# A change to a kernel

A Trainium2 kernel in Tile. Each change is traced through the code before it is run; then its result is given, and at the end why.

## The inputs

From the reference program:

~~~python
D_MODEL = 1024
BATCH = 1
SEQ = 256
DEPTH = 2
A_HEADS = 4
A_DK = 128
A_DV = 128
CONV_K = 4
B_HEADS = 4
B_DK = 128
B_DV = 128
CHUNK = 64
C_HEADS = 16
C_KV_HEADS = 4
C_GROUP = C_HEADS // C_KV_HEADS
C_HD = 64
WINDOW = 128
ROPE_THETA = 10000.0
D_FF = 4 * D_MODEL
PLE_DIM = 256
EPS = 1e-6
N_EVEN = (DEPTH + 1) // 2
N_ODD = DEPTH // 2
A_QK = A_HEADS * A_DK
A_V = A_HEADS * A_DV
B_QK = B_HEADS * B_DK
B_V = B_HEADS * B_DV
A_CONV_CH = 2 * A_QK + A_V
A_COLS = 2 * A_QK + A_V + 2 * A_HEADS + A_V
B_COLS = 2 * B_QK + B_V + 2 * B_HEADS + B_V
IN_COLS = A_COLS + B_COLS
MIX_AB = A_V + B_V
C_Q = C_HEADS * C_HD
C_KV = C_KV_HEADS * C_HD
C_COLS = C_Q + 2 * C_KV
F32 = jnp.float32
MEM_LEN = 256
N_HEADS_GROUP = 4
HEAD_DIM = 64
GROUP_WIDTH = N_HEADS_GROUP * HEAD_DIM
N_GROUPS = 5
MIX_WIDTH = N_GROUPS * GROUP_WIDTH
MLA_Q_RANK = 192
MLA_KV_RANK = 128
MLA_NOPE_DIM = 64
MLA_ROPE_DIM = 32
MLA_QK_DIM = MLA_NOPE_DIM + MLA_ROPE_DIM
DIFF_QK_DIM = HEAD_DIM // 2
MOBA_TOPK = 3
def setup_inputs(seed=0):
    out = dict(first_inputs(seed))
    for name, value in second_inputs(seed + 1).items():
        if name != "x":
            out[name + "_2"] = value
    return out
def setup_inputs(seed=0):
    import zlib
    import numpy as np
    out = dict(_drawn_inputs(seed))
    spreads = {}
    factors = {'i_bias_b': 64.0,
     'attn_norm_2': 3.189,
     'mem_norm_2': 8.0,
     'mla_cq_norm_2': 8.0,
     'mla_ckv_norm_2': 8.0,
     'mla_q_norm_2': 8.0,
     'mla_k_norm_2': 8.0,
     'fox_q_norm_2': 8.0,
     'fox_k_norm_2': 8.0,
     'moba_q_norm_2': 8.0,
     'moba_k_norm_2': 8.0,
     'diff_lambda_2': 5.048,
     'diff_q_norm_2': 8.0,
     'diff_k_norm_2': 8.0,
     'diff_sub_norm_2': 6.961,
     'mem_q_norm_2': 8.0,
     'mem_k_norm_2': 8.0,
     'ffn_conv_b_2': 8.0}
    for name, (base, spread) in spreads.items():
        noise = np.random.default_rng([zlib.crc32(name.encode()), seed]).standard_normal(out[name].shape)
        drawn = base * np.exp(spread * noise) if base else spread * noise
        out[name] = jnp.asarray(drawn.astype(out[name].dtype))
    for name, factor in factors.items():
        out[name] = (out[name] * factor).astype(out[name].dtype)
    return out
~~~

## The kernel

This version passes the check below. Parts that the changes do not touch are left out, as marked.

~~~python
import math
from contextlib import ExitStack
import numpy as np
import concourse.bass as bass
import concourse.tile as tile
from concourse import mybir
from concourse._compat import with_exitstack
F32 = mybir.dt.float32
F32R = mybir.dt.float32r
BF16 = mybir.dt.bfloat16
I32 = mybir.dt.int32
AF = mybir.ActivationFunctionType
OP = mybir.AluOpType
AX = mybir.AxisListType.X
P = 128
D = 1024
EPS = 1e-6
NEG = -1e30
NRAW = 2
NHL = 4
NW2 = 32
NGB = 3
NSM = 64
PARTS = 4
SLACK = 2
AHEAD = 3000
COLS = {}
ROWS = {}
def _put(table, name, width):
    at = sum(w for _, w in table.values())
    table[name] = (at, width)
# ... lines 32 to 41 left out
NCOLS = sum(w for _, w in COLS.values())
_put(ROWS, "freq", 60)
_put(ROWS, "sinks", 16)
for _l in range(2):
    _put(ROWS, f"lam{_l}", 128)
    _put(ROWS, f"sub{_l}", 64)
    _put(ROWS, f"gcq{_l}", 192)
# ... lines 49 to 54 left out
NROWS = sum(w for _, w in ROWS.values())
CF = {}
for _n, _w in (("ident", 128), ("ones", 128), ("triu", 128), ("oneh", 65)):
    _put(CF, _n, _w)
NCF = sum(w for _, w in CF.values())
CB = {}
for _n, _w in (("ident", 128), ("m0", 512), ("m1", 512), ("mc", 512), ("mt", 512), ("mb", 384), ("inv", 7 * 128)):
    _put(CB, _n, _w)
NCB = sum(w for _, w in CB.values())
def _constants():
# ... lines 65 to 69 left out
    def setf(name, v):
        at, w = CF[name]
        f[:, at : at + w] = v
# ... lines 73 to 78 left out
        same = (row // (2 * b)) == (col // (2 * b))
# ... lines 80 to 87 left out
    def setb(name, v):
        at, w = CB[name]
        b[:, at : at + w] = v
    setb("ident", np.eye(P))
    setb("m0", np.tile(tri, (1, 4)))
# ... lines 93 to 97 left out
    setb("mt", np.tile(trit, (1, 4)))
# ... lines 99 to 101 left out
def _tpack(w):
    c = w.shape[1]
    return w.reshape(8, P, c // 256, 256).transpose(2, 1, 0, 3).reshape(c // 256, P, 2048)
def _npack(w, n, kpb):
    k, c = w.shape
    kb = k // P // kpb
    return w.reshape(kb, kpb, P, c // n, n).transpose(3, 0, 2, 1, 4).reshape((c // n) * kb, P, kpb * n)
def layout(x):
    f32 = np.float32
    A = {}
# ... lines 112 to 140 left out
        A[f"wm{l}"] = np.concatenate([uq, x["mla_w_ukv_2"][l]], 1)[None]
        A[f"wk{l}"] = _npack(x["mem_w_kv_2"][l], 512, 4)
        A[f"wo{l}"] = _npack(x["w_o_2"][l], 1024, 2)
        A[f"fg{l}"] = _tpack(x["ffn_w_gate_2"][l])
        A[f"fu{l}"] = _tpack(x["ffn_w_up_2"][l])
        A[f"fd{l}"] = _npack(x["ffn_w_down_2"][l], 1024, 2)
    ng = x["norm_gains"]
    rows = [ng[l, i] for l in range(2) for i in range(4)]
    rows += [x[n][l] for n in ("attn_norm_2", "ffn_norm_2", "mem_norm_2") for l in range(2)]
    rows += [np.concatenate([np.tile(x["norm_a"][0], 4), x["norm_b"][0].reshape(-1)]),
             x["b_qkv_c"][0][:1024], np.concatenate([x["b_qkv_c"][0][1024:], np.zeros(512, f32)]), x["b_o_c"][0]]
    A["gb"] = np.broadcast_to(np.stack(rows, 0)[:, None, :], (len(rows), P, D))
    cols = np.zeros((P, NCOLS), f32)
    def setc(name, v):
        at, wd = COLS[name]
        cols[: v.shape[0], at : at + wd] = v.reshape(v.shape[0], wd)
    setc("conv", x["conv_a"][0].reshape(4, 12, P).transpose(2, 1, 0).reshape(P, 48))
    gb = np.zeros((P, 1), f32)
    gs = np.ones((P, 1), f32)
    for q, b in ((0, x["dt_bias"][0]), (1, x["f_bias_b"][0]), (3, x["i_bias_b"][0])):
        gb[32 * q : 32 * q + 4, 0] = b
    gs[32:64] = -1.0
    al = np.zeros((P, 1), f32)
    al[0:4, 0] = x["a_log"][0]
    setc("gbias", gb)
    setc("gsgn", gs)
    setc("alog", al)
    one = np.ones(64, f32)
    def setk(name, g, n):
        if COLS[name][1] == 1:
            return setc(name, np.tile(g, n))
        z = np.zeros((n, g.size, n), f32)
        for i in range(n):
            z[i, :, i] = g
        setc(name, z.reshape(P, n))
    setk("half", one, 2)
    for l in range(2):
        setc(f"mla_q{l}", np.concatenate([one[:32], x["mla_q_norm_2"][l][32:]]))
        setc(f"mla_k{l}", np.concatenate([one[:32], x["mla_k_norm_2"][l][32:]]))
        for s in ("q", "k"):
            setc(f"fox_{s}{l}", np.concatenate([x[f"fox_{s}_norm_2"][l], one[:1]]))
            m = np.concatenate([one[:16], x[f"moba_{s}_norm_2"][l][16:]])
            setk(f"moba_{s}{l}", m, 2)
            d = np.concatenate([one[:8], x[f"diff_{s}_norm_2"][l][8:]])
            setk(f"diff_{s}{l}", d, 4)
            setk(f"mem_{s}{l}", x[f"mem_{s}_norm_2"][l], 2)
        cw = np.concatenate([x["ffn_conv_w_2"][l], x["ffn_conv_b_2"][l][None]], 0)
        setc(f"fconv{l}", cw.reshape(4, 22, P).transpose(2, 1, 0).reshape(P, 88))
    A["cols"] = cols
    r = np.zeros((NROWS,), f32)
    def setr(name, v):
        at, wd = ROWS[name]
        r[at : at + wd] = v
    fr = [f32(10000.0) ** (-np.arange(32, dtype=f32) / f32(32))]
    for rot in (32, 16, 8):
        fr.append(f32(500000.0) ** (-np.arange(0, rot, 2, dtype=f32) / f32(rot)))
    setr("freq", np.concatenate(fr))
    setr("sinks", x["sinks_c"][0])
    for l in range(2):
        setr(f"lam{l}", x["diff_lambda_2"][l].reshape(-1))
        setr(f"sub{l}", x["diff_sub_norm_2"][l])
        setr(f"gcq{l}", x["mla_cq_norm_2"][l])
        setr(f"gckv{l}", x["mla_ckv_norm_2"][l])
        setr(f"foxb{l}", x["fox_b_f_2"][l])
        for n, wd in (("mla", 32), ("moba", 16), ("diff", 8)):
            for s in ("q", "k"):
                g = x[f"{n}_{s}_norm_2"][l][:wd]
                setr(f"rg_{n}_{s}{l}", g)
                setr(f"rs_{n}_{s}{l}", np.concatenate([g[wd // 2 :], g[: wd // 2]]))
    A["rows"] = np.broadcast_to(r[None], (P, NROWS))
    A["cf"], A["cb"] = _constants()
    return {k: np.ascontiguousarray(v) for k, v in A.items()}
class Op:
    __slots__ = ("eng", "call", "args", "kwargs", "cost", "lag", "preds", "succs", "tiles", "table", "rank", "done")
def _size(ap):
    n = 1
    for s in ap.shape[1:]:
        n *= s
    return n
class Recorder:
    TABLES = {AF.Ln: 1, AF.Sin: 2, AF.Silu: 3}
    LAG = {"pe": {"pe": 0, "act": 197, "dve": 196, "pool": 197, "sp": 1300},
           "act": {"pe": 271, "act": 160, "dve": 142, "pool": 155, "sp": 1300},
           "dve": {"pe": 270, "act": 128, "dve": 127, "pool": 155, "sp": 1300},
           "pool": {"pe": 200, "act": 90, "dve": 69, "pool": 97, "sp": 1300},
           "sp": dict.fromkeys(("pe", "act", "dve", "pool", "sp"), 1600)}
    def __init__(self, nc):
        self.engines = {"pe": nc.tensor, "act": nc.scalar, "dve": nc.vector, "pool": nc.gpsimd, "sp": nc.sync}
        self.ops, self.pools, self.tile_pool, self.seen = [], {}, {}, {}
    def engine(self, name):
        rec = self
        class Engine:
            def __getattr__(self, call):
                return lambda *a, **k: rec.note(name, call, a, k)
        return Engine()
    def new(self, pool, bufs, tile):
        self.pools[pool] = bufs
        self.tile_pool[tile.name] = pool
        return tile
    def box(self, x):
        ap = x if isinstance(x, bass.AP) else x[:, :]
        if ap.space == bass.MemoryType.DRAM:
            return None
        if ap.space == bass.MemoryType.PSUM:
            return ap.name, 0, P, 0, 1
        steps = ap.ap
        row = 1
        for s in ap.tensor.shape[1:]:
            row *= s
        p0, f0 = divmod(ap.offset, row)
        return ap.name, p0, p0 + steps[0][1], f0, f0 + sum((n - 1) * s for s, n in steps[1:]) + 1
    def note(self, eng, call, args, kwargs):
        op = Op()
        op.eng, op.call, op.args, op.kwargs = eng, call, args, kwargs
        op.preds, op.succs, op.tiles = {}, [], []
        op.table = self.TABLES.get(args[2], 0) if call == "activation" and args[2] != AF.Copy else None
        isap = lambda x: hasattr(x, "tensor") or hasattr(x, "tag_meta")
        outs = [kwargs[k] for k in ("out", "accum_out") if k in kwargs and isap(kwargs[k])]
        ins = [v for k, v in kwargs.items() if k not in ("out", "accum_out") and isap(v)]
        rest = [a for a in args if isap(a)]
        if "out" not in kwargs:
            outs.append(rest.pop(0))
        op.cost, op.lag = self.price(op, outs[-1], rest + ins), self.LAG[eng]
        i = len(self.ops)
        for x, write in [(x, False) for x in rest + ins] + [(x, True) for x in outs]:
            b = self.box(x)
            if b is not None:
                self.touch(i, op, b, write)
        self.ops.append(op)
    def touch(self, i, op, b, write):
        name = b[0]
        if name not in self.seen:
            self.seen[name] = ([], [])
        if name not in op.tiles and name in self.tile_pool:
            op.tiles.append(name)
        reads, writes = self.seen[name]
        def meet(o):
            return o[1] < b[2] and b[1] < o[2] and o[3] < b[4] and b[3] < o[4]
        for j, o in writes + reads if write else writes:
            if j != i and meet(o):
                op.preds[j] = True
        if write:
            def kept(o):
                return not (b[1] <= o[1] and o[2] <= b[2] and b[3] <= o[3] and o[4] <= b[4])
            reads[:] = [(j, o) for j, o in reads if kept(o) or j == i]
            writes[:] = [(j, o) for j, o in writes if kept(o)]
            writes.append((i, b))
        else:
            reads.append((i, b))
    def price(self, op, out, ins):
        n = _size(ins[0] if op.call == "tensor_reduce" else out)
        per_row = sum(x.shape[-1] == 1 and len(x.shape) == 2 for x in ins[1:]) if n > 1 else 0
        psum = any(x.space == bass.MemoryType.PSUM for x in ins)
        if op.eng == "pe":
            if op.call == "transpose":
                return 107
            return 0.417 * _size(ins[1]) * (1 if ins[1].dtype in (F32R, BF16) else 4)
        if op.eng == "act":
            return n / 1.2 + (51 if psum else 93) + 93 * (per_row + ("accum_out" in op.kwargs))
        if op.eng == "dve":
            single = op.call in ("tensor_scalar", "tensor_copy") and not psum
            rate = 6.25 if op.call == "reciprocal" else 0.52 if single else 1.04
            return 69 + rate * n + 61 * per_row * (op.call != "tensor_tensor")
        if op.eng == "pool":
            return 38 + 0.82 * n if op.call == "memset" else 170 + 2.5 * n + 66 * per_row
        return 50 + P * 4 * n / 360.0
    def order(self):
        ops = self.ops
        n = len(ops)
        for i, op in enumerate(ops):
            for j in op.preds:
                ops[j].succs.append(i)
        for op in reversed(ops):
            op.rank = op.cost + max((ops[j].rank + op.lag[ops[j].eng] for j in op.succs), default=0.0)
        first, last = {}, {}
        for i, op in enumerate(ops):
            for t in op.tiles:
                first.setdefault(t, i)
                last[t] = i
        left = {}
        for op in ops:
            for t in op.tiles:
                left[t] = left.get(t, 0) + 1
        use = {p: np.zeros(n + 1, np.int32) for p in self.pools}
        pool = self.tile_pool
        for t in first:
            use[pool[t]][first[t] : last[t] + 1] += 1
        for p, u in use.items():
            assert u.max() <= self.pools[p], (p, int(u.max()), self.pools[p])
        slots = {p: [0.0] * b for p, b in self.pools.items()}
        wait = [len(op.preds) for op in ops]
        ready_at = [0.0] * n
        free = {e: 0.0 for e in self.engines}
        table, taken = 0, set()
        avail = {e: [] for e in self.engines}
        for i, op in enumerate(ops):
            if not wait[i]:
                avail[op.eng].append(i)
        p0, gone, out = 0, [False] * n, []
        while len(out) < n:
            best = None
            for e, cand in avail.items():
                pick = None
                limit = p0 + AHEAD
                for i in cand:
                    if i > limit:
                        continue
                    op = ops[i]
                    at = max(free[e], ready_at[i])
                    if pick is not None and at > pick[0] and at > pick[3]:
                        continue
                    ok = True
                    for t in op.tiles:
                        if t not in taken:
                            p = pool[t]
                            if first[t] > p0 and use[p][p0 : first[t]].max() >= self.pools[p]:
                                ok = False
                                break
                            at = max(at, min(slots[p]))
                    if not ok:
                        continue
                    key = (max(at, free[e]), -op.rank)
                    if pick is None or key < pick[1]:
                        pick = (at, key, i, free[e])
                if pick is not None and (best is None or pick[0] < best[0]):
                    best = (pick[0], pick[2])
            at, i = best
            op = ops[i]
            cost = op.cost
            if op.table is not None and op.table != table:
                cost += 1300
                table = op.table
            end = at + cost
            free[op.eng] = end
            avail[op.eng].remove(i)
            gone[i] = True
            out.append((at, i))
            for t in op.tiles:
                p = pool[t]
                if t not in taken:
                    taken.add(t)
                    slots[p].remove(min(slots[p]))
                    use[p][p0 : first[t]] += 1
                left[t] -= 1
                if not left[t]:
                    slots[p].append(end + 150)
                    use[p][p0 : last[t] + 1] -= 1
            for j in op.succs:
                ready_at[j] = max(ready_at[j], end + op.lag[ops[j].eng])
                wait[j] -= 1
                if not wait[j]:
                    avail[ops[j].eng].append(j)
            while p0 < n and gone[p0]:
                p0 += 1
        self.total, self.starts = max(free.values()), {i: at for at, i in out}
        return [i for _, i in out]
    def issue(self):
        for i in self.order():
            op = self.ops[i]
            getattr(self.engines[op.eng], op.call)(*op.args, **op.kwargs)
class Loom:
    def __init__(self):
        self.chains, self.finished, self.busy = [], set(), False
    def spawn(self, chain, key=None):
        self.chains.append((chain, key))
        self.step()
    def step(self):
        if self.busy:
            return
        self.busy = moved = True
        while moved:
            moved = False
            for c in list(self.chains):
                if c not in self.chains:
                    continue
                while True:
                    x = next(c[0], self)
                    if x is Loom:
                        break
                    moved = True
                    if x is self:
                        self.chains.remove(c)
                        self.finished.add(c[1])
                        break
        self.busy = False
    def join(self, *keys):
        self.step()
        assert all(k in self.finished for k in keys), keys
    def drain(self):
        self.step()
        assert not self.chains, [c[1] for c in self.chains]
    def until(self, ready, *keys):
        while not all(k in ready for k in keys):
            yield Loom
@with_exitstack
def program(ctx, tc, A, out, dbg=None):
    nc = tc.nc
    rec = Recorder(nc)
    act, dve, pe, sp, pool = (rec.engine(n) for n in ("act", "dve", "pe", "sp", "pool"))
    uid = [0]
    loom = Loom()
    cpool = ctx.enter_context(tc.tile_pool(name="cpool", bufs=1))
    rawp = ctx.enter_context(tc.tile_pool(name="rawp", bufs=NRAW))
    hlp = ctx.enter_context(tc.tile_pool(name="hlp", bufs=NHL))
    w2p = ctx.enter_context(tc.tile_pool(name="w2p", bufs=NW2))
    gbp = ctx.enter_context(tc.tile_pool(name="gbp", bufs=NGB))
    smp = ctx.enter_context(tc.tile_pool(name="smp", bufs=NSM))
    psp = ctx.enter_context(tc.tile_pool(name="psp", bufs=8, space=bass.MemoryType.PSUM))
    def nm(s):
        uid[0] += 1
        return f"{s}{uid[0]}"
    def w2(a=None, dt=F32):
        t = rec.new("w2", NW2 - SLACK, w2p.tile([P, 512], dt, tag="w2", name=nm("w")))
        return t.rearrange("p (a b) -> p a b", a=a) if a else t[:, :]
    def small(w=32):
        t = rec.new("sm", NSM - SLACK, smp.tile([P, 32], F32, tag="sm", name=nm("s")))
        return t[:, :w]
    def acc():
        return rec.new("ps", 8, psp.tile([P, 512], F32, tag="ps", name=nm("ps")))[:, :]
    def wk(a=None):
        t = acc()
        return t.rearrange("p (a b) -> p a b", a=a) if a else t
    def f(ap):
        return ap.bitcast(F32)
    def fold(ap, a):
        return ap.rearrange("p (a b) -> p a b", a=a)
    def flat(ap):
        return ap.rearrange("p a b -> p (a b)")
    def bc(ap, n):
        s = list(ap.shape)
        return ap.unsqueeze(len(s)).to_broadcast(s + [n])
    def bm(ap, n):
        s = list(ap.shape)
        return ap.unsqueeze(1).to_broadcast([s[0], n] + s[1:])
    def ts(t):
        return slice(t * P, (t + 1) * P)
    def halves(ap):
        return [ap[:, 0:512], ap[:, 512:1024]]
    def dump(name, ap):
        if dbg is not None and name in dbg:
            sp.dma_start(out=dbg[name], in_=ap)
    def dumph(n):
        for t in range(2):
            dump(f"{n}_{t}", h[t])
    cf = cpool.tile([P, NCF], F32, name="cf")
    cb = cpool.tile([P, NCB], BF16, name="cb")
    cols = cpool.tile([P, NCOLS], F32, name="cols")
    rows = cpool.tile([P, NROWS], F32, name="rows")
    pos = cpool.tile([P, 4], I32, name="pos")
    h = [cpool.tile([P, D], F32, name=f"h{t}") for t in range(2)]
    aTh = cpool.tile([P, 8, 256], F32R, name="aTh")
    aTl = cpool.tile([P, 8, 256], F32R, name="aTl")
    def gain(i):
        t = rec.new("gb", NGB, gbp.tile([P, D], F32, tag="gb", name=nm("gb")))
        sp.dma_start(out=t, in_=A["gb"][i])
        return t
    def cfv(n):
        at, w = CF[n]
        return cf[:, at : at + w]
    def cbv(n):
        at, w = CB[n]
        return cb[:, at : at + w]
    def col(n, i=0):
        at, w = COLS[n]
        return cols[:, at + i : at + i + 1]
    def rowv(n):
        at, w = ROWS[n]
        return rows[:, at : at + w]
    ident = cfv("ident")
    identb = cbv("ident")
    def pick(row):
        return ident[:, row : row + 1].to_broadcast([P, P])
    def block(name, i, k, w):
        n = k * w
        raw = rec.new("raw", NRAW, rawp.tile([P, 2048], F32, tag="raw", name=nm("raw")))
        sp.dma_start(out=raw[:, :n], in_=A[name][i])
        hi = rec.new("hi", NHL, hlp.tile([P, 2048], F32R, tag="hi", name=nm("hi")))
        lo = rec.new("lo", NHL, hlp.tile([P, 2048], F32R, tag="lo", name=nm("lo")))
        for j in range(PARTS):
            c = slice(j * n // PARTS, (j + 1) * n // PARTS)
            act.activation(hi[:, c], raw[:, c], AF.Copy)
            dve.tensor_tensor(lo[:, c], raw[:, c], f(hi[:, c]), op=OP.subtract)
        return fold(hi[:, :n], k), fold(lo[:, :n], k)
    def split_into(hi, lo, src):
        act.activation(hi, src, AF.Copy)
        dve.tensor_tensor(lo, src, f(hi), op=OP.subtract)
    def tmm(bank, hi, lo, n=2):
        for j in range(n):
            c = ts(j)
            o = bank[:, j, :]
            for k in range(8):
                pe.matmul(o, hi[:, k, c], aTh[:, k, :], start=(k == 0), stop=False)
                pe.matmul(o, hi[:, k, c], aTl[:, k, :], start=False, stop=False)
                pe.matmul(o, lo[:, k, c], aTh[:, k, :], start=False, stop=(k == 7))
                if k % 4 == 3:
                    loom.step()
    def nmm(banks, a, hi, lo, first, last, n=512):
        for i, b in enumerate(banks):
            pe.matmul(b[:, :n], a[0], hi[:, i * n : (i + 1) * n], start=first, stop=False)
        for i, b in enumerate(banks):
            pe.matmul(b[:, :n], a[0], lo[:, i * n : (i + 1) * n], start=False, stop=False)
        for i, b in enumerate(banks):
            pe.matmul(b[:, :n], a[1], hi[:, i * n : (i + 1) * n], start=False, stop=last)
    def lagged(n, lag):
        return [x for i in range(n + lag) for x in ((i, 0), (i - lag, 1)) if 0 <= x[0] < n]
    def tail_lagged(n, tail):
        s = [(i, t) for i in range(n - tail) for t in range(2)]
        return s + [(i, t) for t in range(2) for i in range(n - tail, n)]
    def stream(name, items, acts, kpb, halves_, n, seq, done, before=None):
# ... lines 550 to 555 left out
        banks, live = {}, {}
# ... lines 557 to 573 left out
    def a_T(t, k):
        return aTh[:, k, ts(t)], aTl[:, k, ts(t)]
    def rsqrt_of(x, w, eng, buf=None):
        new = (lambda: small(w)[: x.shape[0]]) if buf is None else (lambda: buf()[: x.shape[0], :w])
        z, t, q = new(), new(), new()
        dve.tensor_scalar(z.bitcast(I32), x.bitcast(I32), -0.5, 1597463007.0, op0=OP.mult, op1=OP.add)
        c = 3.0 / 8.0
        def xzz():
            if w == 1:
                eng.tensor_scalar(t, z, z, x, op0=OP.mult, op1=OP.mult)
            else:
                eng.tensor_tensor(t, z, z, op=OP.mult)
                eng.tensor_tensor(t, t, x, op=OP.mult)
        def addmul(o, a, s, b):
            if w == 1:
                eng.tensor_scalar(o, a, s, b, op0=OP.add, op1=OP.mult)
            elif eng is dve:
                eng.scalar_tensor_tensor(o, a, s, b, op0=OP.add, op1=OP.mult)
            else:
                p = new()
                eng.tensor_scalar(p, a, s, None, op0=OP.add)
                eng.tensor_tensor(o, p, b, op=OP.mult)
# ... lines 596 to 602 left out
    def rsq(ms, w=1, eng=None):
        x = small(w)
        dve.tensor_scalar(x, ms, EPS, None, op0=OP.add)
        return rsqrt_of(x, w, eng or pool)
    def meansq(srcs, d):
        s = small(len(srcs))
        for i, a in enumerate(srcs):
            act.activation(w2()[:, : a.shape[-1]], a, AF.Square, scale=d ** -0.5, accum_out=s[:, i : i + 1])
        if len(srcs) == 1:
            return s
        o = small(1)
        dve.tensor_tensor(o, s[:, 0:1], s[:, 1:2], op=OP.add)
        return o
    def transposes(srcs):
        b = wk(4)
        for i, s in enumerate(srcs):
            pe.transpose(b[: s.shape[-1], i, :], s, ident)
        return b
    def to_aT(t, q, src):
        b = transposes([src[:, ts(i)] for i in range(4)])
        split_into(aTh[:, 4 * q : 4 * q + 4, ts(t)], aTl[:, 4 * q : 4 * q + 4, ts(t)], b)
    def pair_T(src):
        b = transposes([src[:, ts(i)] for i in range(2)])
        d = w2(4, F32R)
        split_into(d[:, 0:2, :], d[:, 2:4, :], b[:, 0:2, :])
        return lambda j: (d[:, j, :], d[:, 2 + j, :])
    def four_T(src):
        b = transposes([src[:, ts(i)] for i in range(4)])
        hi, lo = w2(4, F32R), w2(4, F32R)
        split_into(hi, lo, b)
        return lambda j: (hi[:, j, :], lo[:, j, :])
    def scaled_T(t, g, r):
        xs = [w2(), w2()]
        for q in range(2):
            dve.tensor_tensor(xs[q], halves(h[t])[q], halves(g)[q], op=OP.mult)
        yield
        for q in range(2):
            to_aT(t, q, xs[q])
        r[t] = rsq(meansq(halves(h[t]), D))
    def normed_T(t, g):
        r = rsq(meansq(halves(h[t]), D))
        xs = [w2(), w2()]
        for q in range(2):
            dve.scalar_tensor_tensor(xs[q], halves(h[t])[q], r, halves(g)[q], op0=OP.mult, op1=OP.mult)
        yield
        for q in range(2):
            to_aT(t, q, xs[q])
# ... lines 650 to 663 left out
    def rope(dst, x, tc_, ts_, nh, half):
        n = 2 * half
        a = fold(w2()[:, : nh * n], nh)
        b = fold(w2()[:, : nh * n], nh)
        dve.tensor_tensor(a, x, bm(tc_, nh), op=OP.mult)
        dve.tensor_tensor(b[:, :, :half], x[:, :, half:], bm(ts_[:, :half], nh), op=OP.mult)
        dve.tensor_tensor(b[:, :, half:], x[:, :, :half], bm(ts_[:, half:], nh), op=OP.mult)
        dve.tensor_tensor(dst, a, b, op=OP.add)
    def scores(t, qT, kT, heads, nk, mask):
        b = wk(len(heads))
        n = len(heads)
        for i, hd in enumerate(heads):
            pe.matmul(b[:, i, :nk], qT(hd)[:, ts(t)], kT(hd)[:, :nk], start=(mask is None or i == 0), stop=(mask is None))
        if mask is not None:
            pe.matmul(flat(b)[:, : n * nk], identb, mask, start=False, stop=True)
        return b
# ... lines 680 to 698 left out
    def flat_T(e, n):
        b = transposes([e[:, ts(i)] for i in range(n)])
        pT = w2(4)
        act.activation(pT[:, :n, :], b[:, :n, :], AF.Copy)
        return pT
# ... lines 704 to 734 left out
    def mixer_ab(end):
# ... lines 736 to 834 left out
        def delta(hp):
            q, k = st["c", hp], st["c", 2 + hp]
            R = st["R"]
# ... lines 838 to 866 left out
            Y = w2(4)
# ... lines 868 to 870 left out
            X = w2(4)
            act.activation(X, b, AF.Copy)
            for lv in range(1, 7):
# ... lines 874 to 885 left out
                if lv < 6:
# ... lines 887 to 891 left out
                    X = xn
                yn = w2(4)
                dve.tensor_tensor(yn, Y, yb, op=OP.subtract)
                Y = yn
# ... lines 896 to 909 left out
            S = w2(4)
# ... lines 911 to 953 left out
        def mlstm(hp):
            yield from loom.until(st, *[(n, t) for n in ("r", "en", "o") for t in range(2)], ("vb", 0, hp), ("vb", 1, hp))
            qb, kb = st["b", hp], st["b", 2 + hp]
            R = st["R"]
# ... lines 958 to 1020 left out
        def b_copy(bi, ps):
            yy = w2(2)
            act.activation(yy, ps, AF.Copy)
            st["b", bi] = yy
# ... lines 1025 to 1053 left out
        def before(it, t):
            j = it[1]
            loom.join(*([("B", j - 2)] if j >= 2 else [("A", j, t)]))
# ... lines 1057 to 1074 left out
            yield
            yield
            b = transposes([flat(y)[:, ts(i)] for i in range(4)])
            for i in range(2):
                if c < 2:
                    act.activation(qT[2 * c + i][:, :, ts(t)], b[:, 2 * i : 2 * i + 2, :], AF.Copy)
                else:
                    for u in range(2):
                        act.activation(kT[u][i][:, :, ts(t)], b[:, 2 * i : 2 * i + 2, :], AF.Copy, scale=col("half", u))
            if c == 2:
                vn[t] = fold(x[:, 256:512], 4)
                return
            for g in (2 * c, 2 * c + 1):
                loom.spawn(attention(t, lambda hd: qT[hd // 4][:, (hd // 2) % 2, :],
                                     lambda hd: kT[hd % 2][hd // 8][:, (hd // 4) % 2, :],
                                     lambda s, hd: vn[s][:, hd // 4, :],
                                     lambda a, g=g: done.__setitem__((g, t), a), 0.125,
                                     [4 * g + i for i in range(4)], rowv("sinks")[:, 4 * g : 4 * g + 4], "mc"), ("C", g, t))
        def nat_done(c, t, banks):
            loom.spawn(prep(c, t, banks[0]), ("prep", c, t))
        items = [(c, 2 * c + i, 4 * i) for c in (2, 0, 1) for i in range(2)]
        stream("w1n", items, a_T, 4, 1, 512, lagged(6, 2), nat_done)
        items = [(0, j, 2 * j) for j in range(4)]
        stream("w1o", items, lambda t, k: done[k // 2, t](k % 2), 2, 2, 512, tail_lagged(4, 2), end,
               lambda it, t: loom.join(("C", it[1], t)))
    def pre_ff1(l, t, banks, g1, g2, r, bias=None):
        if bias is not None:
            m = []
            for q in range(2):
                y = w2()
                dve.tensor_tensor(y, banks[q], halves(bias)[q], op=OP.add)
                m.append(y)
            banks = m
        residual(t, banks, g1)
        yield from scaled_T(t, g2, r)
    def per_layer_input(l):
        pr = w2()
        sp.dma_start(out=pr, in_=A["pT"][l])
        ph, pl = w2(2, F32R), w2(2, F32R)
        split_into(ph, pl, fold(pr, 2))
        pw = [None, None]
        def done(c, t, banks):
            pw[t] = [w2(), w2()]
            for q in range(2):
                act.activation(pw[t][q], banks[q], AF.Copy, scale=0.5)
        stream(f"wp{l}", [(0, 0, 0)], lambda t, k: (ph[:, k, ts(t)], pl[:, k, ts(t)]), 2, 2, 512, [(0, 0), (0, 1)], done)
        return pw
    def ff1(l, r, pw, end):
        down = [[acc(), acc()], [acc(), acc()]]
        n = 16
        def up(u):
            hi, lo = block(f"wu{l}", u, 8, 256)
            ps = wk(2)
            tmm(ps, hi, lo)
            a, sq = w2(2), w2(2)
            hh, hl = w2(2, F32R), w2(2, F32R)
            act.activation(a, ps, AF.Relu)
            dve.tensor_tensor(sq, a, a, op=OP.mult)
            split_into(hh, hl, sq)
            return hh, hl
        def dn(u, hid, w, t):
            for j in range(2):
                nmm(down[t], (hid[0][:, j, ts(t)], hid[1][:, j, ts(t)]), w[0][:, j, :], w[1][:, j, :],
                    u == 0 and j == 0, u == n - 1 and j == 1)
                loom.step()
        prev = up(0)
        for u in range(1, n):
            cur = up(u)
            w = block(f"wd{l}", u - 1, 2, 1024)
            if u < n - 1:
                dn(u - 1, prev, w, 0)
                dn(u - 1, prev, w, 1)
            else:
                w_, prev_ = w, prev
            prev = cur
        w = block(f"wd{l}", n - 1, 2, 1024)
        g3 = gain(4 * l + 3)
        def post(t):
            r2 = small(1)
            dve.tensor_tensor(r2, r[t], r[t], op=OP.mult)
            residual(t, down[t], g3, pre=r2)
            yield
            yield
            for q in range(2):
                to_aT(t, q, halves(h[t])[q])
        for t in range(2):
            dn(n - 2, prev_, w_, t)
            dn(n - 1, prev, w, t)
            loom.spawn(post(t), ("post", l, t))
        def gate_done(c, t, banks):
            loom.spawn(gate(t, banks), ("gate", l, t))
        def gate(t, banks):
            for q in range(2):
                s = w2()
                act.activation(s, banks[q], AF.Tanh, scale=0.5)
                dve.scalar_tensor_tensor(s, s, 1.0, pw[t][q], op0=OP.add, op1=OP.mult)
                hq = halves(h[t])[q]
                dve.tensor_tensor(hq, hq, s, op=OP.add)
            yield from end(t)
        stream(f"wg{l}", [(0, j, 2 * j) for j in range(4)], a_T, 2, 2, 512, lagged(4, 2), gate_done,
               lambda it, t: loom.join(("post", l, t)))
    def headnorm(x, dst, nh, d):
        sq = fold(w2()[:, : nh * d], nh)
        act.activation(sq, x, AF.Square, scale=d ** -0.5)
        ms = small(nh)
        dve.tensor_reduce(ms, sq, axis=AX, op=OP.add)
        r = rsq(ms, nh)
        dve.tensor_tensor(dst, x, bc(r, d), op=OP.mult)
    def pairs_T(t, x, dst, g):
        b = transposes([flat(x[:, 2 * i : 2 * i + 2, :]) for i in range(2)])
        for i, d in enumerate(dst if isinstance(dst, list) else [dst]):
            act.activation(d[:, :, ts(t)], b[:, 0:2, :], AF.Copy, scale=col(g, i))
    def heads_T(t, x, dst, k, g):
        b = transposes([x(i) for i in range(4)])
        for i in range(2):
            act.activation(dst[i][:k, :, ts(t)], b[:k, 2 * i : 2 * i + 2, :], AF.Copy, scale=col(g)[:k])
    def pair_view(T):
        return lambda hd: (T[hd % 2] if isinstance(T, list) else T)[:, hd // 2, :]
    def memory_T(l):
        g = gain(12 + l)
        parts, r = {}, {}
        def chain(t):
            xm, xs = [w2(), w2()], [w2(), w2()]
            for q in range(2):
                sp.dma_start(out=xm[q], in_=A["memx"][t][:, q * 512 : (q + 1) * 512])
                dve.tensor_tensor(xs[q], xm[q], halves(g)[q], op=OP.mult)
            r[t] = rsq(meansq(xm, D))
            yield
            for q in range(2):
                parts[t, q] = four_T(xs[q])
                yield
        for t in range(2):
            loom.spawn(chain(t), ("memT", l, t))
        return parts, r
    def memory(l, parts, r):
        kT, v = [w2(2), w2(2)], {}
        def prep(t, bank):
            x = w2()
            act.activation(x, bank, AF.Copy, scale=r[t])
            kn = w2(8)[:, 0:4, :]
            headnorm(fold(x[:, 0:256], 4), kn, 4, 64)
            v[t] = fold(x[:, 256:512], 4)
            yield
            yield
            pairs_T(t, kn, kT, f"mem_k{l}")
        def done(c, t, banks):
            loom.spawn(prep(t, banks[0]), ("mem", l, t))
        loom.join(("memT", l, 0), ("memT", l, 1))
        stream(f"wk{l}", [(0, 0, 0), (0, 1, 4)], lambda t, k: parts[t, k // 4](k % 4), 4, 1, 512, tail_lagged(2, 2), done)
        return kT, v
    def rope_tables2(l):
        tab = {}
        for n, w, at in (("mla", 32, 32), ("moba", 16, 48), ("diff", 8, 56)):
            for s in ("q", "k"):
                for t in range(2):
                    a = cpool.tile([P, 2 * w], F32, tag=f"tab{n}{s}{t}", name=nm("tab"))
                    hw = w // 2
                    c_, s_ = cos_[t][:, at : at + hw], sin_[t][:, at : at + hw]
                    av = a.rearrange("p (u a b) -> p u a b", u=2, a=2)
                    dve.tensor_tensor(av[:, 0], bm(c_, 2), fold(rowv(f"rg_{n}_{s}{l}"), 2), op=OP.mult)
                    dve.tensor_tensor(av[:, 1], bm(s_, 2), fold(rowv(f"rs_{n}_{s}{l}"), 2), op=OP.mult)
                    dve.tensor_scalar(a[:, w : w + hw], a[:, w : w + hw], -1.0, None, op0=OP.mult)
                    tab[n, s, t] = (a[:, 0:w], a[:, w : 2 * w])
        lv = rowv(f"lam{l}")
        lp, l2, lam = small(), small(2), small(1)
        lq = small()
        dve.tensor_tensor(lp, lv[:, 0:32], lv[:, 32:64], op=OP.mult)
        dve.tensor_tensor(lq, lv[:, 64:96], lv[:, 96:128], op=OP.mult)
        dve.tensor_reduce(l2[:, 0:1], lp, axis=AX, op=OP.add)
        dve.tensor_reduce(l2[:, 1:2], lq, axis=AX, op=OP.add)
        act.activation(l2, l2, AF.Exp)
        lam_t = cpool.tile([P, 1], F32, tag="lam", name=nm("lam"))
        dve.tensor_tensor(lam, l2[:, 0:1], l2[:, 1:2], op=OP.subtract)
        dve.tensor_scalar(lam_t, lam, 0.8 - 0.6 * math.exp(-0.3 * l), None, op0=OP.add)
        return tab, lam_t
    def mixers2(l, r, mem, tab, lam, end):
        lam_init = 0.8 - 0.6 * math.exp(-0.3 * l)
        done, st = {}, {}
        def put(g, t):
            return lambda a: done.__setitem__((g, t), a)
        def group0(t, bank):
            x = w2()
            act.activation(x[:, :356], bank[:, :356], AF.Copy, scale=r[t])
            ms = small(4)
            j = w2()
            act.activation(j[:, 0:192], x[:, 0:192], AF.Square, scale=192 ** -0.5, accum_out=ms[:, 0:1])
            act.activation(j[:, 192:320], x[:, 192:320], AF.Square, scale=128 ** -0.5, accum_out=ms[:, 1:2])
            act.activation(j[:, 320:352], x[:, 320:352], AF.Square, scale=32 ** -0.5, accum_out=ms[:, 2:3])
            rr = rsq(ms[:, 0:3], 3)
            cn = w2()
            pool.memset(cn[:, 192:256], 0.0)
            dve.scalar_tensor_tensor(cn[:, 0:192], x[:, 0:192], rr[:, 0:1], rowv(f"gcq{l}"), op0=OP.mult, op1=OP.mult)
            dve.scalar_tensor_tensor(cn[:, 256:384], x[:, 192:320], rr[:, 1:2], rowv(f"gckv{l}"), op0=OP.mult, op1=OP.mult)
            kr, kr2, fx = small(), small(), small(4)
            dve.tensor_scalar(kr, x[:, 320:352], rr[:, 2:3], None, op0=OP.mult)
            rope(kr2.unsqueeze(1), kr.unsqueeze(1), *tab["mla", "k", t], 1, 16)
            dve.tensor_tensor(fx, x[:, 352:356], rowv(f"foxb{l}"), op=OP.add)
            st["fx", t] = fx
            yield
            yield
            b = transposes([cn[:, ts(i)] for i in range(3)])
            ch, cl = w2(4, F32R), w2(4, F32R)
            split_into(ch[:, 0:3, :], cl[:, 0:3, :], b[:, 0:3, :])
            if t == 0:
                hi, lo = block(f"wm{l}", 0, 1, 1280)
                st["wm"] = hi[:, 0, :], lo[:, 0, :]
                st["qTa"], st["kTa"] = [w2(2), w2(2)], [w2(2), w2(2)]
            hi, lo = st["wm"]
            yield
            qb, kb = wk(), wk()
            for k in range(2):
                c = slice(k * 384, (k + 1) * 384)
                nmm([qb], (ch[:, k, :], cl[:, k, :]), hi[:, c], lo[:, c], k == 0, k == 1, 384)
            nmm([kb], (ch[:, 2, :], cl[:, 2, :]), hi[:, 768:1280], lo[:, 768:1280], True, True)
            q = fold(w2()[:, :384], 4)
            act.activation(q, fold(qb[:, :384], 4), AF.Copy)
            kv = w2(4)
            act.activation(kv, fold(kb, 4), AF.Copy)
            st["va", t] = kv
            q2, k2 = fold(w2()[:, :384], 4), fold(w2()[:, :384], 4)
            ms = small(12)
            sq, sk = fold(w2()[:, :384], 4), fold(w2()[:, :256], 4)
            act.activation(sq[:, :, 0:32], q[:, :, 0:32], AF.Square, scale=32 ** -0.5)
            act.activation(sq[:, :, 32:96], q[:, :, 32:96], AF.Square, scale=0.125)
            act.activation(sk, kv[:, :, 0:64], AF.Square, scale=0.125)
            dve.tensor_reduce(ms[:, 0:4], sq[:, :, 0:32], axis=AX, op=OP.add)
            dve.tensor_reduce(ms[:, 4:8], sq[:, :, 32:96], axis=AX, op=OP.add)
            dve.tensor_reduce(ms[:, 8:12], sk, axis=AX, op=OP.add)
            rr = rsq(ms, 12)
            dve.tensor_tensor(q2[:, :, 0:32], q[:, :, 0:32], bc(rr[:, 0:4], 32), op=OP.mult)
            dve.tensor_tensor(q2[:, :, 32:96], q[:, :, 32:96], bc(rr[:, 4:8], 64), op=OP.mult)
            rope(q2[:, :, 0:32], q2[:, :, 0:32], *tab["mla", "q", t], 4, 16)
            dve.tensor_tensor(k2[:, :, 32:96], kv[:, :, 0:64], bc(rr[:, 8:12], 64), op=OP.mult)
            dve.tensor_copy(k2[:, :, 0:32], bm(kr2, 4))
            yield
            yield
            yield
            qT, kT = st["qTa"], st["kTa"]
            heads_T(t, lambda i: q2[:, i, :], qT, 96, f"mla_q{l}")
            heads_T(t, lambda i: k2[:, i, :], kT, 96, f"mla_k{l}")
            loom.spawn(attention(t, lambda hd: qT[hd // 2][:96, hd % 2, :], lambda hd: kT[hd // 2][:96, hd % 2, :],
                                 lambda s, hd: st["va", s][:, hd, 64:128], put(0, t), 96 ** -0.5, range(4)), (l, 0, t))
        def forget():
            y, e, u, z, ln, lg = (small(8) for _ in range(6))
            for t in range(2):
                dve.tensor_copy(y[:, 4 * t : 4 * t + 4], st["fx", t])
            dve.scalar_tensor_tensor(e, y, -1.0, y, op0=OP.mult, op1=OP.min)
            act.activation(e, e, AF.Exp)
            dve.tensor_scalar(u, e, 1.0, None, op0=OP.add)
            act.activation(ln, u, AF.Ln)
            dve.tensor_scalar(u, u, -1.0, None, op0=OP.add)
            dve.scalar_tensor_tensor(z, u, 0.0, e, op0=OP.is_equal, op1=OP.mult)
            dve.tensor_scalar(u, u, 1e-30, None, op0=OP.max)
            dve.reciprocal(u, u)
            dve.tensor_tensor(ln, ln, e, op=OP.mult)
            dve.tensor_tensor(ln, ln, u, op=OP.mult)
            dve.tensor_tensor(ln, ln, z, op=OP.add)
            dve.scalar_tensor_tensor(lg, y, 0.0, ln, op0=OP.min, op1=OP.subtract)
            yield
            yield
            b = wk()
            pe.matmul(b[:, 0:4], cfv("triu"), lg[:, 0:4], start=True, stop=True)
            pe.matmul(b[:, 4:8], cfv("triu"), lg[:, 4:8], start=True, stop=False)
            pe.matmul(b[:, 4:8], cfv("ones"), lg[:, 0:4], start=False, stop=True)
            c = small(8)
            dve.tensor_scalar(c, b[:, 0:8], -8.0, None, op0=OP.mult)
            st["decay"] = c
        def foxqk(t, bank):
            yield from loom.until(st, "decay")
            x, sq = w2(8), w2(8)
            act.activation(x, fold(bank, 8), AF.Copy, scale=r[t])
            act.activation(sq, x, AF.Square, scale=0.125)
            ms = small(8)
            dve.tensor_reduce(ms, sq, axis=AX, op=OP.add)
            rr = rsq(ms, 8)
            qa, ka = w2(4), w2(4)
            pool.memset(qa[:, :, 65:128], 0.0)
            pool.memset(ka[:, :, 65:128], 0.0)
            pool.memset(qa[:, :, 64:65], 1.0)
            dve.tensor_tensor(qa[:, :, 0:64], x[:, 0:4, :], bc(rr[:, 0:4], 64), op=OP.mult)
            dve.tensor_tensor(ka[:, :, 0:64], x[:, 4:8, :], bc(rr[:, 4:8], 64), op=OP.mult)
            dve.tensor_copy(ka[:, :, 64], st["decay"][:, 4 * t : 4 * t + 4])
            if t == 0:
                st["qTf"], st["kTf"] = [w2(2), w2(2)], [w2(2), w2(2)]
            yield
            yield
            heads_T(t, lambda i: qa[:, i, :], st["qTf"], 128, f"fox_q{l}")
            heads_T(t, lambda i: ka[:, i, :], st["kTf"], 128, f"fox_k{l}")
        def foxv_memq(t, bank):
            x = w2(8)
            act.activation(x, fold(bank, 8), AF.Copy, scale=r[t])
            st["vf", t] = x
            qm = w2(8)[:, 0:4, :]
            headnorm(x[:, 4:8, :], qm, 4, 64)
            if t == 0:
                st["qTm"] = w2(2)
            yield
            yield
            pairs_T(t, qm, st["qTm"], f"mem_q{l}")
            yield from loom.until(loom.finished, (l, "p", 0, t))
            qT, kT = st["qTf"], st["kTf"]
            loom.spawn(attention(t, lambda hd: qT[hd // 2][:, hd % 2, :], lambda hd: kT[hd // 2][:, hd % 2, :],
                                 lambda s, hd: st["vf", s][:, hd, :], put(1, t), 0.125, range(4)), (l, 1, t))
            yield from loom.until(loom.finished, ("mem", l, 0), ("mem", l, 1))
            loom.spawn(attention(t, pair_view(st["qTm"]), pair_view(mem[0]), lambda s, hd: mem[1][s][:, hd, :], put(4, t),
                                 0.125, range(4), causal=False), (l, 4, t))
        def mobaqk(t, bank):
            x, y = w2(8), w2(8)
            act.activation(x, fold(bank, 8), AF.Copy, scale=r[t])
            headnorm(x, y, 8, 64)
            rope(y[:, 0:4, 0:16], y[:, 0:4, 0:16], *tab["moba", "q", t], 4, 8)
            rope(y[:, 4:8, 0:16], y[:, 4:8, 0:16], *tab["moba", "k", t], 4, 8)
            if t == 0:
                st["qTo"], st["kTo"] = w2(2), [w2(2), w2(2)]
            yield
            yield
            yield
            pairs_T(t, y[:, 0:4, :], st["qTo"], f"moba_q{l}")
            pairs_T(t, y[:, 4:8, :], st["kTo"], f"moba_k{l}")
            yield from loom.until(st, ("vo", t))
            loom.spawn(attention(t, pair_view(st["qTo"]), pair_view(st["kTo"]), lambda s, hd: st["vo", s][:, hd, :],
                                 put(2, t), 0.125, range(4)), (l, 2, t))
        def values(t, bank):
            x = w2(8)
            act.activation(x, fold(bank, 8), AF.Copy, scale=r[t])
            st["vo", t] = x
            yield from loom.until(loom.finished, (l, "p", 4, t))
            loom.spawn(differential(t), (l, 3, t))
        def diffqk(t, bank):
            x, y = w2(16), w2(16)
            act.activation(x, fold(bank, 16), AF.Copy, scale=r[t])
            headnorm(x, y, 16, 32)
            rope(y[:, 0:8, 0:8], y[:, 0:8, 0:8], *tab["diff", "q", t], 8, 4)
            rope(y[:, 8:16, 0:8], y[:, 8:16, 0:8], *tab["diff", "k", t], 8, 4)
            if t == 0:
                st["qTd"], st["kTd"] = w2(2), [w2(2) for _ in range(4)]
# ... lines 1411 to 1417 left out
        def differential(t):
# ... lines 1419 to 1422 left out
            for g in range(4 // per):
# ... lines 1424 to 1430 left out
                rv = rd[:, :nh].rearrange("p (a b) -> p a b", b=2)
                dve.tensor_scalar(rv[:, :, 1], rv[:, :, 1], lam, None, op0=OP.mult)
                pm = w2()
                for i in range(per):
# ... lines 1435 to 1458 left out
        def done0(c, t, banks):
            loom.spawn(group0(t, banks[0]), (l, "g0", t))
        stream(f"wi0{l}", [(0, 0, 0), (0, 1, 4)], a_T, 4, 1, 356, lagged(2, 1), done0)
        preps = {4: diffqk, 3: values, 0: foxqk, 1: foxv_memq, 2: mobaqk}
        def done1(c, t, banks):
            loom.spawn(preps[c](t, banks[0]), (l, "p", c, t))
        items = [(c, 2 * c + i, 4 * i) for c in (4, 3, 0, 1, 2) for i in range(2)]
        spawned = []
        def before1(it, t):
            if it[0] == 3 and not spawned:
                spawned.append(1)
                loom.join((l, "g0", 0), (l, "g0", 1))
                loom.spawn(forget(), (l, "forget"))
# ... lines 1472 to 1497 left out
        def dn(u, hid, w, t):
            for j in range(2):
                nmm(down[t], (hid[0][:, j, ts(t)], hid[1][:, j, ts(t)]), w[0][:, j, :], w[1][:, j, :],
                    u == 0 and j == 0, u == n - 1 and j == 1)
                loom.step()
# ... lines 1503 to 1517 left out
    def tables():
        posf = cpool.tile([P, 4], F32, name="posf")
# ... lines 1520 to 1525 left out
        for t in range(2):
# ... lines 1527 to 1535 left out
            cs = cpool.tile([P, 128], F32, name=f"rt{t}")
# ... lines 1537 to 1542 left out
            tb = cpool.tile([P, 128], F32, name=f"rc{t}")
# ... lines 1544 to 1564 left out
    def out0(c, t, banks):
        if t == 0:
            g1.append(gain(1))
            g2.append(gain(2))
        loom.spawn(pre_ff1(0, t, banks, g1[0], g2[0], r), ("pre", 0, t))
# ... lines 1570 to 1575 left out
    def into1(t):
        if t == 0:
            gc.append(gain(4))
        yield from scaled_T(t, gc[0], rc)
# ... lines 1580 to 1584 left out
    def out1(c, t, banks):
        if t == 0:
            gbo.append(gain(17))
            g1.append(gain(5))
            g2.append(gain(6))
        loom.spawn(pre_ff1(1, t, banks, g1[0], g2[0], r, gbo[0]), ("pre", 1, t))
# ... lines 1591 to 1596 left out
    def into2(t):
        if t == 0:
            gi.append(gain(8))
        yield from scaled_T(t, gi[0], ri)
    memT = memory_T(0)
    ff1(1, r, pw, into2)
    mem = memory(0, *memT)
    tab, lam = rope_tables2(0)
    loom.drain()
    dumph("f1")
    for l in range(2):
        gf = []
        def out2(c, t, banks):
            if t == 0:
                gf.append(gain(10 + l))
            loom.spawn(to_ff2(t, banks), ("pre2", l, t))
        def to_ff2(t, banks):
            for q in range(2):
                hq = halves(h[t])[q]
                dve.tensor_tensor(hq, banks[q], hq, op=OP.add)
            yield from normed_T(t, gf[0])
        mixers2(l, ri, mem, tab, lam, out2)
        if l == 0:
            memT = memory_T(1)
# ... lines 1621 to 1625 left out
        def after(t, banks):
            for q in range(2):
                hq = halves(h[t])[q]
                dve.tensor_tensor(hq, banks[q], hq, op=OP.add)
                if l == 1:
                    sp.dma_start(out=out[t][:, q * 512 : (q + 1) * 512], in_=hq)
            if l == 0:
                if t == 0:
                    gi.append(gain(9))
                yield from scaled_T(t, gi[0], ri)
        ff2(l, after)
        if l == 0:
            tab, lam = rope_tables2(1)
        loom.drain()
        dumph(f"t{l}")
    with tc.manual_schedule():
        rec.issue()
def kernel(**inputs):
    import concourse.bacc as _bacc
# ... lines 1645 to 1647 left out
    for name, a in layout({k: np.asarray(v) for k, v in inputs.items()}).items():
        arrays[f"in_{name}"] = a
        aps[name] = nc.dram_tensor(f"in_{name}", a.shape, mybir.dt.from_np(a.dtype), kind="ExternalInput").ap()
    out = nc.dram_tensor("out_0_dram", (2, P, D), F32, kind="ExternalOutput").ap()
    with tile.TileContext(nc) as tc:
        program(tc, aps, out)
    r = _run(nc, [arrays], core_ids=[0])
    return r.results[0]["out_0_dram"].reshape(1, 256, D)
~~~

## The check

Each version is built for the chip and then run in the instruction-level simulator with its race detector on. The run must end, and the outputs must be finite and agree with the reference within bounds. A version can fail by a data race, a semaphore race, a deadlock, NaN or inf, wrong values, a read of memory that it has not written, or a refusal by the build. The simulator fills memory that was never written with NaN and refuses most reads of bytes that still belong to an earlier tile. Tile gives a tile its slot at its first write; tiles of one tag take their slots in the order in which the code first writes them, while other ready work may be reordered; a deadlock over slots is found when the kernel is built. The race detector takes semaphore waits and drains, with what follows from them, as order. Queue order serves between TensorE's matmuls and transposes, except in the row-tile case below; on another engine it does not order a compute instruction's write after an earlier compute instruction's read, whatever the distance. It also counts as data races, when nothing orders them, two engines on one PSUM bank and 32-partition quadrant, reads included; two matmuls from different row tiles of one tiling mode into one bank and quadrant; and two Pool instructions in which different Q7 cores both read or both write the same 16 partitions, the cores being counted from each operand's start partition. A wait on an engine's compute instruction covers its earlier compute instructions. Most reads of SBUF or PSUM bytes last written under another tensor's name are refused, padding included.

## Change 1, to the kernel above

~~~diff
--- before.py
+++ after.py
@@ -293,8 +293,8 @@
         psum = any(x.space == bass.MemoryType.PSUM for x in ins)
         if op.eng == "pe":
             if op.call == "transpose":
-                return 107
-            return 0.417 * _size(ins[1]) * (1 if ins[1].dtype in (F32R, BF16) else 4)
+                return 109
+            return 2 + 0.417 * _size(ins[1]) * (1 if ins[1].dtype in (F32R, BF16) else 4)
         if op.eng == "act":
             return n / 1.2 + (51 if psum else 93) + 93 * (per_row + ("accum_out" in op.kwargs))
         if op.eng == "dve":
@@ -1227,7 +1227,8 @@
         for n, w, at in (("mla", 32, 32), ("moba", 16, 48), ("diff", 8, 56)):
             for s in ("q", "k"):
                 for t in range(2):
-                    a = cpool.tile([P, 2 * w], F32, tag=f"tab{n}{s}{t}", name=nm("tab"))
+                    key = f"tab{n}{s}{t}"
+                    a = rec.new(key, 1, cpool.tile([P, 2 * w], F32, tag=key, name=nm("tab")))
                     hw = w // 2
                     c_, s_ = cos_[t][:, at : at + hw], sin_[t][:, at : at + hw]
                     av = a.rearrange("p (u a b) -> p u a b", u=2, a=2)
@@ -1243,7 +1244,7 @@
         dve.tensor_reduce(l2[:, 0:1], lp, axis=AX, op=OP.add)
         dve.tensor_reduce(l2[:, 1:2], lq, axis=AX, op=OP.add)
         act.activation(l2, l2, AF.Exp)
-        lam_t = cpool.tile([P, 1], F32, tag="lam", name=nm("lam"))
+        lam_t = rec.new("lam", 1, cpool.tile([P, 1], F32, tag="lam", name=nm("lam")))
         dve.tensor_tensor(lam, l2[:, 0:1], l2[:, 1:2], op=OP.subtract)
         dve.tensor_scalar(lam_t, lam, 0.8 - 0.6 * math.exp(-0.3 * l), None, op0=OP.add)
         return tab, lam_t
~~~

### Trace

1. Hunks in order.
 - `price`: a PE transpose is priced 109 instead of 107, and each matmul gains 2. No buffer or index is named; `op.cost` feeds `rank`, `end` and `free`, so the issue order of all engines may move.
 - `rope_tables2`, tables: twelve tags `tab{n}{s}{t}` in `cpool`, same shape `[P, 2*w]`, now registered through `rec.new(key, 1, ...)`.
 - `rope_tables2`, lambda: tag `lam`, `[P, 1]`, registered the same way with count 1.

2. Can a price alter which orders are kept? In `order`, an op enters `avail` only when `wait[j]` is zero, and `wait` counts `preds`. `preds` come from `touch`, which reads boxes only. For PSUM, `box` returns `ap.name, 0, P, 0, 1`, so any two accesses of a PSUM tile meet when one writes. The three matmuls per `k` in `tmm` therefore stay in program order, with `start=(k == 0)` first and `stop=(k == 7)` last. The change in cost cannot move an overwrite behind an accumulation, and the sums keep their order. Closed for values.

3. Can the new order exhaust a pool? Before a tile is taken early, `use[p][p0 : first[t]].max() >= self.pools[p]` refuses it. Take "ps", count 8: a ninth tile whose `first` lies beyond `p0` is refused while any position up to it has eight live. After acceptance `use[p][p0 : first[t]] += 1` reserves the interval, and the last accessor subtracts `use[p][p0 : last[t] + 1]`. This test does not contain a price. Closed for "ps", "raw", "hi", "lo", "gb", "w2" and "sm" alike.

4. Is the returned object usable? `new` ends in `return tile`, so `a.rearrange(...)`, `a[:, w : w + hw]` and `lam_t` see the same tile as before. `tile.name` is made from the `nm("tab")` or `nm("lam")` string, and `touch` matches `name in self.tile_pool` on `ap.name`, exactly as `gain` relies on. Pool names "lam" and "tabmlaq0" collide with none of the others. No new operand reaches an engine.

5. Does the assertion `u.max() <= self.pools[p]` hold with count 1? Two tiles exist per key, from `rope_tables2(0)` and `rope_tables2(1)`. Readers of the first are the `rope` calls in `group0`, `mobaqk`, `diffqk`, and `lam` in `differential`, all recorded in `mixers2(0)`. The second call stands after `ff2(l, after)`. Parts of `diffqk`, `differential`, `ff2` and the end of `mixers2` are left out. From the print, `out2` gets the projected mixer outputs, and `ff2` takes its input from `to_ff2` after that, so those readers are recorded earlier. The intervals are disjoint and the maximum is 1.

6. Can the scheduler stall or find `slots[p]` empty? First trip, key "tabmlaq0": slots `[0.0]`, taken by whichever of the writes to `av[:, 0]` or `av[:, 1]` issues first; slots becomes empty. Middle: a write of the layer-1 tile becomes ready, with `first` ahead of `p0`. While the layer-0 tile has an op left, `p0 <= last[t0]`, so `use` at `last[t0]` is 1, and 1 >= 1 gives `ok = False` before `min(slots[p])` matters. Last: the final `rope` read issues, `left` reaches 0, the slot is appended and `use` falls to 0; the layer-1 write may go. If `p0` reaches `first` itself, all earlier ops are gone and the slot is back. The op at `p0` is always eligible, so `best` is not None. The layer-1 tile cannot jump ahead of layer 0 either, since `use` is prefilled.

7. What was the exposure without registration? The two tiles have different names, so `touch` draws no edge from the layer-0 reads to the layer-1 writes. A write issued ahead of a remaining read would need the slot whose release waits on that later read: a cycle. Hunks two and three close precisely this under the shifted order; `ok = False` is the closing line.

8. Are other reused tags unregistered? `w2`, `small`, `acc`, `gain` and `block` all go through `rec.new`. Other `cpool` tiles printed are persistent, individually named (`h0`, `rt{t}`, `rc{t}`). Body lines of `tables` are left out. No bytes are added, as tags and shapes stay.

9. Does a new order expose a race or an unwritten read? Data edges keep each write ahead of its reads: the `pool.memset` of `cn[:, 192:256]` still precedes the transposes by overlap. Across engines, waits are generated from the issued accesses, not the prices. The Trainium skill's warning that PSUM collisions depend on bank and quadrant is met by whole-tile edges with each tile a full bank.

10. Weighing: no step leaves a fault. The riskiest access is the layer-1 write of a `tab` tile into its sole slot, closed by the `use[p][p0 : first[t]].max()` refusal. The forecast is a pass, with residual doubt in the reordered schedule and the lines left out.

Verdict before the run: it passes the check (chance of passing: 91 in 100).

### Result

The version passed the check.

## Why change 1 passed

A near version deadlocked:

~~~text
DeadlockException: Deadlock detected!
Tile raw1954_2043 (needed by I-10652, InstDMACopy from kernel.py::400) is waiting for a slot of tag 'raw' of pool 'rawp' (bufs=2); all of that tag's slots are held by raw1887_1976, raw1990_2079.
Tile tab2184_2273 (needed by I-10513, InstTensorTensor from kernel.py::400) is waiting for a slot of tag 'tabmobaq0' of pool 'cpool' (bufs=1); all of that tag's slots are held by tab1366_1455.
If the tiles on a line above must be live at the same time, raise bufs= for their tag or give some of them another tag.
  line 1652, in kernel: with tile.TileContext(nc) as tc:
~~~

From that version to this one:

~~~diff
--- before.py
+++ after.py
@@ -1228,5 +1228,6 @@
             for s in ("q", "k"):
                 for t in range(2):
-                    a = cpool.tile([P, 2 * w], F32, tag=f"tab{n}{s}{t}", name=nm("tab"))
+                    key = f"tab{n}{s}{t}"
+                    a = rec.new(key, 1, cpool.tile([P, 2 * w], F32, tag=key, name=nm("tab")))
                     hw = w // 2
                     c_, s_ = cos_[t][:, at : at + hw], sin_[t][:, at : at + hw]
@@ -1244,5 +1245,5 @@
         dve.tensor_reduce(l2[:, 1:2], lq, axis=AX, op=OP.add)
         act.activation(l2, l2, AF.Exp)
-        lam_t = cpool.tile([P, 1], F32, tag="lam", name=nm("lam"))
+        lam_t = rec.new("lam", 1, cpool.tile([P, 1], F32, tag="lam", name=nm("lam")))
         dve.tensor_tensor(lam, l2[:, 0:1], l2[:, 1:2], op=OP.subtract)
         dve.tensor_scalar(lam_t, lam, 0.8 - 0.6 * math.exp(-0.3 * l), None, op0=OP.add)
~~~

The riskiest place is the layer-1 write of a `tab` tile into the one slot its tag has in `cpool`. `touch` orders accesses by tile name, so it draws no edge from the layer-0 `rope` reads to that write; both tiles share only a tag. In the near version these tiles are missing from `tile_pool`, so `order` may issue the write ahead of remaining layer-0 reads.

Its message shows the result: I-10513 needs the slot of `tabmobaq0`, held by `tab1366_1455`, while I-10652 finds both `raw` slots held. Every access of a `tab` tile is a vector instruction, so the remaining `rope` reads stand behind I-10513 in its own queue and the slot is never freed. Likely the held `raw` tiles wait for subtractions of `block` queued there too; the message does not print that chain.

With `rec.new(key, 1, ...)` the rule lies in the code: `use[p][p0 : first[t]].max() >= self.pools[p]` sets `ok = False`. As long as a layer-0 access is unissued, `p0` is at most `last` of that tile, where `use` is 1, so the write is refused. `lam` is covered alike; no run names it. The kernel before the change had the same unregistered tiles; only the order that its prices gave kept it clear.

On a chip. No chip run of this version is shown, and a pass in the simulator leaves that open.

The trace in hindsight. Steps 6 and 7 decided it: step 7 names the missing edge and the slot cycle, step 6 shows the refusal, with the count 1 >= 1 holding until the layer-0 tile's last access is issued. Step 9 is loose: `touch` draws its whole-tile PSUM edges only where one access writes, so two reads of one bank by two engines get no edge from it. Twelve tags recount as 3 × 2 × 2.

Step 5 rests partly on left-out lines of `diffqk`, `differential`, `ff2` and `mixers2`, and step 8 on those of `tables`. The pass settles that the count of 1 suffices for each key and for `lam`, and that the reordered schedule is free of deadlock and race in the simulator. The near message confirms the cycle through `tabmobaq0`; its link to `raw` was not foreseen.

To carry over. When a list scheduler issues the instructions and its costs change, check that every tile sharing a tag with another tile is counted in the scheduler's slot model, because edges kept by tile name do not order an old tile's reads before the new tile's first write.
